# A change to a kernel

A Trainium2 kernel in Tile for eight cores. Each change is traced through the code before it is run; then its result is given, and at the end why.

## The inputs

From the reference program:

~~~python
D_MODEL = 1024
BATCH = 1
SEQ = 1024
DEPTH = 1
DN_HEADS = 8
DN_DK = 128
DN_DV = 128
DN_CONV = 4
DN_CHUNK = 64
DIL_GROUPS = ((128, 1), (512, 4), (2048, 16))
DIL_HEADS = 4
DIL_DH = 128
ATT_BLOCK = 128
NORM_EPS = 1e-6
N_DIL = len(DIL_GROUPS)
DN_QK_W = DN_HEADS * DN_DK
DN_V_W = DN_HEADS * DN_DV
DIL_W = DIL_HEADS * DIL_DH
PROJ_SIZES = (DN_QK_W, DN_QK_W, DN_V_W, DN_V_W, DN_HEADS, DN_HEADS,
              N_DIL * DIL_W, N_DIL * DIL_W, N_DIL * DIL_W, DIL_W, D_MODEL, D_MODEL)
PROJ_W = sum(PROJ_SIZES)
kernel_name = "hybrid_deltanet_dilated_alibi_block"
_drawn_inputs = setup_float32
def setup_float32(seed: int = 0) -> dict:
    key = jax.random.key(0)
    ks = jax.random.split(key, 12)
    f32 = jnp.float32
    x = jax.random.normal(ks[0], (BATCH, SEQ, D_MODEL), f32)
    norm_w = 1.0 + 0.01 * jax.random.normal(ks[1], (DEPTH, D_MODEL), f32)
    w_in = jax.random.normal(ks[2], (DEPTH, D_MODEL, PROJ_W), f32) * D_MODEL ** -0.5
    conv_w = jax.random.normal(ks[3], (DEPTH, DN_CONV, 2 * DN_QK_W + DN_V_W), f32) * DN_CONV ** -0.5
    a_log = jnp.log(jax.random.uniform(ks[4], (DEPTH, DN_HEADS), f32, 1.0, 16.0))
    dt = jnp.exp(jax.random.uniform(ks[5], (DEPTH, DN_HEADS), f32, np.log(1e-3), np.log(1e-1)))
    dt_bias = dt + jnp.log(-jnp.expm1(-dt))
    dn_norm_w = 1.0 + 0.01 * jax.random.normal(ks[6], (DEPTH, DN_DV), f32)
    w_o_dn = jax.random.normal(ks[7], (DEPTH, DN_V_W, D_MODEL), f32) * DN_V_W ** -0.5
    w_o_dil = jax.random.normal(ks[8], (DEPTH, DIL_W, D_MODEL), f32) * DIL_W ** -0.5
    w_out = jax.random.normal(ks[9], (DEPTH, D_MODEL, D_MODEL), f32) * D_MODEL ** -0.5
    final_norm_w = 1.0 + 0.01 * jax.random.normal(ks[10], (D_MODEL,), f32)
    return {"x": x, "norm_w": norm_w, "w_in": w_in, "conv_w": conv_w, "a_log": a_log,
            "dt_bias": dt_bias, "dn_norm_w": dn_norm_w, "w_o_dn": w_o_dn, "w_o_dil": w_o_dil,
            "w_out": w_out, "final_norm_w": final_norm_w}
def setup_float32(seed=0):
    import zlib
    import numpy as np
    out = dict(_drawn_inputs(seed))
    spreads = {}
    factors = {'norm_w': 8.0, 'dn_norm_w': 8.0, 'final_norm_w': 5.84}
    for name, (base, spread) in spreads.items():
        noise = np.random.default_rng([zlib.crc32(name.encode()), seed]).standard_normal(out[name].shape)
        drawn = base * np.exp(spread * noise) if base else spread * noise
        out[name] = __import__('jax').numpy.asarray(drawn.astype(out[name].dtype))
    for name, factor in factors.items():
        out[name] = (out[name] * factor).astype(out[name].dtype)
    return out
def setup_inputs():
    return {k: jnp.asarray(v).astype(jnp.bfloat16) for k, v in setup_float32(0).items()}
~~~

## The kernel

This version passes the check below. Parts that the changes do not touch are left out, as marked.

~~~python
import numpy as np
import concourse.bass as bass
from concourse import mybir
BF = mybir.dt.bfloat16
F32 = mybir.dt.float32
F16 = mybir.dt.float16
ACTF = mybir.ActivationFunctionType
ALU = mybir.AluOpType
AX = mybir.AxisListType
EPS = 1e-6
C_QA, C_KA, C_VA, C_ZA, C_BA = 0, 1024, 2048, 3072, 4096
C_QB, C_KB, C_VB, C_ZB, C_GA, C_GB = 4112, 5648, 7184, 8720, 9232, 10256
LEVELS = (2, 4, 8, 16, 32, 64)
def input_shard_spec():
    return {"x": (None, ("core_a", "core_b", "hbm"), None)}
def _tables():
    import ml_dtypes
    bf = ml_dtypes.bfloat16
    t = np.arange(128)
    ident = np.eye(128, dtype=np.float32)
    minc = (t[:, None] <= t[None, :]).astype(np.float32)
    msx = (t[:, None] > t[None, :]).astype(np.float32)
# ... lines 23 to 28 left out
    for b in (1,) + LEVELS:
        i, j = t[:, None], t[None, :]
        lv.append(((i // (2 * b) == j // (2 * b)) & ((i // b) % 2 == 1) & ((j // b) % 2 == 0)).astype(np.uint16))
    cols = [lv[0]]
    for b, m in zip(LEVELS, lv[1:]):
        odd = np.arange(128).reshape(-1, 2, b)[:, 1].reshape(-1)
        cols.append(np.tile(m.T[:, odd], (1, 4)))
    masks = np.concatenate(cols, axis=1).astype(np.uint16)
    BIG = 1e30
    L = np.arange(128)
    d0 = np.zeros((2, 2, 128, 1152), np.float32)
    for par in range(2):
        base = np.array([2 * a + p for p in (par, 1 - par) for a in range(2)])
        k0 = (base[:, None] + 4 * np.arange(128)[None, :]).reshape(-1)
        k1 = np.concatenate([k0 + 512, (base[:, None] + 4 * np.arange(96, 128)[None, :]).reshape(-1)])
        for a in range(2):
            r = par + 2 * a
            dA = (r + 4 * L)[:, None] - k0[None, :]
            dB = (r + 4 * L + 512)[:, None] - k1[None, :]
            d = np.concatenate([dA, dB], axis=1)
            d0[par, a] = np.where((d >= 0) & (d <= 128), d, BIG)
    def g1(lq, lk):
        d = lq[:, None] - lk[None, :]
        return np.where((d >= 0) & (d <= 128), d, BIG)
    def g2(lq, lk):
        d = lq[:, None] - lk[None, :]
        ok = (d >= 0) & (d % 4 == 0) & (d // 4 <= 128)
        return np.where(ok, d // 4, BIG)
# ... lines 57 to 65 left out
def kernel(tc, ins, outs):
# ... lines 67 to 75 left out
    sl_d = nc.inline_tensor(slopes_np, "c_sl")
    pid = nc.partition_id()
    hd = nc.snap(pid // 2)
    par = nc.snap(pid % 2)
    NL = 1 + len(LEVELS)
    import contextlib
    es = contextlib.ExitStack()
    with es:
        const = es.enter_context(tc.sbuf_pool(name="const", bufs=1))
        big = es.enter_context(tc.sbuf_pool(name="big", bufs=1))
# ... lines 86 to 90 left out
        def PA(shape, dt=F32):
            return psA.tile(shape, dt, name="pa", tag="pa")
        def PB(shape, dt=F32):
            return psB.tile(shape, dt, name="pb", tag="pb")
        def PC(shape, dt=F32):
            return psC.tile(shape, dt, name="pc", tag="pc")
        xs = const.tile([128, 1024], BF, name="xs")
        sq = const.tile([128, 640], BF, name="sq")
        sqf = const.tile([128, 256], F32, name="sqf")
        mk = const.tile([128, 128 + (NL - 1) * 256], mybir.dt.uint16, name="mk")
        nw8 = const.tile([8, 128], BF, name="nw8")
        def load_cols(t, col, ks=slice(0, 8), eng=nc.sync):
            eng.dma_start(out=t, in_=w_in.rearrange("(k p) c -> p k c", p=128)[:, ks, col])
        dnww = big.tile([128, 4, 8, 128], BF, name="dnww", tag="dnw")
        wk_a, wv_a, wq_a, wz_a = (dnww[:, i] for i in range(4))
        wba = const.tile([128, 8, 16], BF, name="wba")
        cw = const.tile([128, 3, 4], BF, name="cw")
        hp = const.tile([128, 2], BF, name="hp")
        dnw = const.tile([128, 1], BF, name="dnw_")
        warm = const.tile([128, 1], F32, name="warm")
        XH = 640
        nc.sync.dma_start(out=xs[:, 0:XH], in_=x[:, 0:XH])
        nc.sync.dma_start(out=xs[:, XH:1024], in_=x[:, XH:1024])
        nc.vector.memset(warm[:], 0.0)
        nc.scalar.activation(warm[:], warm[:], ACTF.Softplus)
        nc.sync.dma_start(out=sq[:, 0:256], in_=sq_d[:, 0:256])
        nc.sync.dma_start(out=nw8[:], in_=ins["norm_w"][0].rearrange("(k p) -> k p", p=128))
        load_cols(wk_a, bass.ds(C_KA + pid * 128, 128))
        load_cols(wv_a[:, 0:4], bass.ds(C_VA + pid * 128, 128), slice(0, 4))
        def load_cw(i):
            nc.sync.dma_start(out=cw[:, i, :], in_=ins["conv_w"][0].rearrange("j c -> c j")[bass.ds(pid * 128 + i * 1024, 128), :])
        load_cw(1)
        attw = big.tile([128, 10, 8, 128], BF, name="attw", tag="attw")
        d0 = const.tile([128, 2, 1152], BF, name="d0")
        d12 = const.tile([128, 768], BF, name="d12")
        slope = const.tile([128, 3], F32, name="slope")
        def loads():
            load_cols(wba[:], slice(C_BA, C_BA + 16))
            nc.sync.dma_start(out=hp[:, 0:1], in_=ins["a_log"][0:1, bass.ds(pid, 1)].to_broadcast([128, 1]))
            nc.sync.dma_start(out=hp[:, 1:2], in_=ins["dt_bias"][0:1, bass.ds(pid, 1)].to_broadcast([128, 1]))
            load_cols(wv_a[:, 4:8], bass.ds(C_VA + pid * 128, 128), slice(4, 8))
            nc.sync.dma_start(out=sq[:, 256:640], in_=sq_d[:, 256:640])
            nc.sync.dma_start(out=sqf[:], in_=sqf_d[:, :])
            load_cw(2)
            load_cw(0)
            nc.sync.dma_start(out=dnw[:], in_=ins["dn_norm_w"].rearrange("o c -> c o"))
            nc.sync.dma_start(out=mk[:], in_=mk_d[:, :])
            load_cols(wq_a, bass.ds(C_QA + pid * 128, 128))
            load_cols(attw[:, 3], bass.ds(C_KB + hd * 128, 128))
            load_cols(attw[:, 6], bass.ds(C_VB + hd * 128, 128))
            load_cols(attw[:, 0], bass.ds(C_QB + hd * 128, 128))
            for g in (1, 2):
                load_cols(attw[:, 3 + g], bass.ds(C_KB + g * 512 + hd * 128, 128))
                load_cols(attw[:, g], bass.ds(C_QB + g * 512 + hd * 128, 128))
            for a in range(2):
                nc.sync.dma_start(out=d0[:, a, :], in_=d0_d[bass.ds(par, 1), a].rearrange("o p f -> (o p) f"))
            nc.sync.dma_start(out=d12[:], in_=d12_d[:, :])
            nc.sync.dma_start(out=slope[:], in_=sl_d[bass.ds(pid, 1)].rearrange("o p f -> (o p) f"))
            for g in (1, 2):
                load_cols(attw[:, 6 + g], bass.ds(C_VB + g * 512 + hd * 128, 128))
            load_cols(attw[:, 9], bass.ds(C_ZB + hd * 128, 128))
            load_cols(wz_a, bass.ds(C_ZA + pid * 128, 128))
        wqb, wkb, wvb, wzb = [attw[:, i] for i in range(3)], [attw[:, 3 + i] for i in range(3)], [attw[:, 6 + i] for i in range(3)], attw[:, 9]
        perm, ident, minc, msx, cmask = (sq[:, i * 128:(i + 1) * 128] for i in range(5))
        mincf, permTf = sqf[:, 0:128], sqf[:, 128:256]
        lvm = [mk[:, 0:128].unsqueeze(1).to_broadcast([128, 4, 128])] + [mk[:, 128 + i * 256:384 + i * 256] for i in range(NL - 1)]
        uk = wk.tile([128, 1032], BF, name="u", tag="u")
        uv = wk.tile([128, 1032], BF, name="u", tag="u")
        nc.gpsimd.memset(uk[:, 0:8], 0.0)
        nc.gpsimd.memset(uv[:, 0:8], 0.0)
        mh = const.tile([128, 16], F32, name="mh")
        nc.gpsimd.memset(mh[:], -0.5)
        wpow = const.tile([128, 1], F32, name="wpow")
        nc.gpsimd.memset(wpow[:], 1.0)
        nc.gpsimd.tensor_tensor(out=wpow[:], in0=wpow[:], in1=mh[:, 0:1], op=ALU.pow)
        ones = const.tile([128, 128], BF, name="ones")
        nc.gpsimd.memset(ones[:], 1.0)
        onesf = const.tile([128, 128], F32, name="onesf")
        nc.gpsimd.memset(onesf[:], 1.0)
        id16 = const.tile([128, 128], F16, name="id16")
        identb = ident.unsqueeze(1).to_broadcast([128, 4, 128])
        Tb = [big.tile([128, 4, 128], BF, name=f"Tb{hf}") for hf in range(2)]
        Qb = [[big.tile([128, 4, 128], BF, name=f"Qb{hf}_{i}") for i in range(NL - 1)] for hf in range(2)]
        def after(inst, prev):
            tc.add_manual_dep(inst.ins, prev.ins.name, mybir.DependencyInfo(mybir.DependencyClass.NoSync, mybir.DependencyReason.DATA), reason="order")
            return inst
        def rsqrt(dst, src, n):
            return nc.gpsimd.tensor_tensor(out=dst, in0=src, in1=mh[:, 0:n], op=ALU.pow)
        me = big.tile([128, 8, 128], F16, name="me")
        hT = big.tile([128, 8, 8, 128], F16, name="hT", tag="hT")
        def hs(k, hf):
            return hT[:, hf * 4:hf * 4 + 4, k, :]
        def v4(p):
            return p[:].rearrange("p (n t) -> p n t", n=4)
        nwf = const.tile([128, 8], F32, name="nwf")
        wz = const.tile([128, 512], BF, name="wz")
        nc.vector.memset(wz[:], 0.0)
        junkA = wk.tile([128, 1024], BF, name="junkA", tag="t2k")
        junkD = wk.tile([128, 1024], BF, name="junkD", tag="t2k")
        ss = const.tile([128, 3], F32, name="ss")
        rs = const.tile([128, 1], F32, name="rs")
        dgn = const.tile([128, 128], F16, name="dgn")
        def turn(j):
            pt = (PB if j % 2 == 0 else PC)([128, 2, 128])
            for k2 in range(2):
                k = 2 * j + k2
                nc.tensor.matmul(pt[:, k2, :], xs[:, k * 128:(k + 1) * 128], dgn[:], start=True, stop=True)
            return pt
        def evac(j, pt):
            if j % 2:
                for k2 in range(2):
                    k = 2 * j + k2
                    nc.scalar.activation(me[:, k, :], pt[:, k2, :], ACTF.Copy, scale=nwf[:, k:k + 1])
            else:
                nc.vector.tensor_tensor(out=me[:, 2 * j:2 * j + 2, :], in0=pt[:], in1=nwf[:, 2 * j:2 * j + 2].unsqueeze(2).to_broadcast([128, 2, 128]), op=ALU.mult)
        def idle(n, cols=512):
            for i in range(n):
                nc.tensor.matmul(pw[:, 0:cols], wz[:, 0:128], wz[:, 0:cols], start=True, stop=True)
        wbas = const.tile([128, 8, 2], BF, name="wbas")
        hpf = const.tile([128, 2], F32, name="hpf")
        ea = const.tile([128, 1], F32, name="ea")
        def conv(u, idx, dve=(), prev=None):
            acc = []
            last_i = None
            for hf in range(2):
                a = wk.tile([128, 512], F32, name="cacc", bufs=4)
                for i in range(4):
                    o = 5 + i + hf * 512
                    w = cwf[:, idx, i:i + 1]
                    if hf in dve:
                        if i == 0:
                            after(nc.vector.tensor_scalar(out=a[:], in0=u[:, o:o + 512], scalar1=w, scalar2=None, op0=ALU.mult), prev)
                        else:
                            nc.vector.scalar_tensor_tensor(out=a[:], in0=u[:, o:o + 512], scalar=w, in1=a[:], op0=ALU.mult, op1=ALU.add)
                        continue
                    m = a if i == 0 else wk.tile([128, 512], F32, name="cm", bufs=1)
                    last_i = nc.gpsimd.tensor_tensor(out=m[:], in0=u[:, o:o + 512], in1=w.to_broadcast([128, 512]), op=ALU.mult)
                    if i:
                        last_i = nc.gpsimd.tensor_tensor(out=a[:], in0=a[:], in1=m[:], op=ALU.add)
                acc.append(a)
            return acc, last_i
        def silu(acc, name, prev):
            s = big.tile([128, 1024], BF, name=f"s_{name}")
            for hf in range(2):
                th = wk.tile([128, 512], BF, name="th")
                after(nc.scalar.activation(th[:], acc[hf][:], ACTF.Tanh), prev[0])
                after(nc.vector.scalar_tensor_tensor(out=s[:, hf * 512:(hf + 1) * 512], in0=th[:], scalar=1.0, in1=acc[hf][:], op0=ALU.add, op1=ALU.mult), prev[1])
            return s
        def sumsq(s):
            s2 = wk.tile([128, 1024], BF, name="s2", tag="hx")
            p = PB([128, 8])
            for n in range(8):
                if n % 4 == 0:
                    nc.scalar.activation(s2[:, n * 128:n * 128 + 512], s[:, n * 128:n * 128 + 512], ACTF.Square)
                nc.tensor.matmul(p[:, n:n + 1], s2[:, n * 128:(n + 1) * 128], ones[:, 0:1], start=True, stop=True)
            return p
        def uview(u, hf):
            return u[:, 8 + hf * 512:520 + hf * 512].rearrange("p (n l c) -> p n l c", n=4, c=4)
        def cview(p):
            return p[:].rearrange("p (n c l) -> p n l c", n=4, c=4)
        kT = big.tile([128, 1024], BF, name="s_k")
        def kconv(hf):
            p = PA([128, 512])
            for i in range(4):
                o = 5 + i + hf * 512
                nc.tensor.matmul(p[:], dg[:, i, :], uk[:, o:o + 512], start=(i == 0), stop=(i == 3))
            return p, wk.tile([128, 512], BF, name="th")
        def ktanh(c):
            nc.scalar.activation(c[1][:], c[0][:], ACTF.Tanh)
        def ksilu(hf, p, th):
            nc.vector.scalar_tensor_tensor(out=kT[:, hf * 512:(hf + 1) * 512], in0=th[:], scalar=1.0, in1=p[:], op0=ALU.add, op1=ALU.mult)
        bap = const.tile([128, 8], F32, name="bap")
        beta = const.tile([128, 8], F32, name="beta")
        sp = const.tile([128, 8], F32, name="sp")
        nea = const.tile([128, 1], F32, name="nea")
        spb = sp[:].unsqueeze(2).to_broadcast([128, 8, 128])
        msg = big.tile([128, 8, 128], BF, name="msg")
        gam = big.tile([128, 8, 128], BF, name="gam")
        s2 = wk.tile([128, 1024], BF, name="s2", tag="hx")
        ssk = const.tile([128, 8], F32, name="ssk")
        cc_ = const.tile([128, 8], F32, name="cc_")
        NN = big.tile([128, 8, 128], BF, name="NN")
        cwf = const.tile([128, 3, 4], F32, name="cwf")
        dg = const.tile([128, 4, 128], BF, name="dg")
        U = [None, None]
        fills = Tb + Qb[0] + Qb[1]
        def fill(n):
            for t_ in fills[:n]:
                nc.vector.tensor_copy(out=t_[:], in_=identb)
            del fills[:n]
        def gamma_mm(hf):
            sl = slice(hf * 4, hf * 4 + 4)
            p = PB([128, 4, 128])
            nc.tensor.matmul(p[:], minc, msg[:, sl, :], start=True, stop=True)
            return p
        def kscale(hf):
            sl = slice(hf * 4, hf * 4 + 4)
            p = PC([128, 4])
            for n in range(4):
                nc.tensor.matmul(p[:, n:n + 1], s2[:, hf * 512 + n * 128:hf * 512 + (n + 1) * 128], ones[:, 0:1], start=True, stop=True)
            nc.vector.tensor_scalar(out=ssk[:, sl], in0=p[:], scalar1=EPS, scalar2=None, op0=ALU.add)
            rk2 = sm.tile([128, 4], F32, name="rk2")
            nc.vector.reciprocal(rk2[:], ssk[:, sl])
            nc.vector.scalar_tensor_tensor(out=cc_[:, sl], in0=rk2[:], scalar=-1.0, in1=beta[:, sl], op0=ALU.mult, op1=ALU.mult)
        def kk(hf):
            p = PC([128, 4, 128])
            for c in range(4):
                ts = slice((hf * 4 + c) * 128, (hf * 4 + c + 1) * 128)
                nc.tensor.matmul(p[:, c, :], kT[:, ts], kT[:, ts], start=True, stop=True)
            return p
        def tbase(hf, p):
            for c in range(4):
                n = hf * 4 + c
                nc.vector.scalar_tensor_tensor(out=NN[:, n, :], in0=p[:, c, :], scalar=cc_[:, n:n + 1], in1=gam[:, n, :], op0=ALU.mult, op1=ALU.mult)
            nc.vector.copy_predicated(out=Tb[hf][:], mask=lvm[0], data=NN[:, hf * 4:hf * 4 + 4, :])
        def ubase(hf):
            p = PB([128, 4, 128], BF)
            for c in range(4):
                nc.tensor.transpose(p[:, c, :], Tb[hf][:, c, :], ident)
            u = big.tile([128, 4, 128], BF, name=f"U{hf}")
            nc.scalar.copy(u[:], p[:])
            U[hf] = u
        def half(ap, b, par_):
            return ap.rearrange("p c (k e b) -> p (c k) e b", e=2, b=b)[:, :, par_, :]
        def halfc(ap, c, b, par_):
            return ap[:, c, :].rearrange("p (k e b) -> p k e b", e=2, b=b)[:, :, par_, :]
        def level(i, hf, part):
# ... lines 318 to 320 left out
            if part == 0:
                p = PB([128, 256])
                for c in range(4):
                    nc.tensor.matmul(p[:, c * 64:(c + 1) * 64].rearrange("p (k b) -> p k b", **sh), NN[:, hf * 4 + c, :], halfc(u, c, b, 1), start=True, stop=True)
                r_ = nc.vector.copy_predicated(out=half(q_[:], b, 1), mask=lvm[i].rearrange("p (k b) -> p k b", b=b), data=p[:].rearrange("p (k b) -> p k b", b=b))
                return r_
            p = PB([128, 256])
            for c in range(4):
                nc.tensor.matmul(p[:, c * 64:(c + 1) * 64].rearrange("p (k b) -> p k b", **sh), t[:, c, :], halfc(q_, c, b, 1), start=True, stop=True)
            tl_a = nc.scalar.copy(half(u[:], b, 1), p[:].rearrange("p (k b) -> p k b", b=b))
            if i < NL - 1:
                p = PB([128, 256])
                for c in range(4):
                    nc.tensor.matmul(p[:, c * 64:(c + 1) * 64].rearrange("p (k b) -> p k b", **sh), q_[:, c, :], halfc(t, c, b, 0), start=True, stop=True)
                if hf:
                    nc.vector.tensor_copy(out=half(t[:], b, 0), in_=p[:].rearrange("p (k b) -> p k b", b=b))
# ... lines 337 to 339 left out
        kb0 = big.tile([128, 2, 2, 256], F16, name="kb0")
        def kbproj(p, ks):
            for k in ks:
                nc.tensor.matmul(p[:], wkb[0][:, k, :], hTp[:, k].rearrange("p a l -> p (a l)"), start=(k == 0), stop=(k == 7))
        def proj(p, w, hf, ks):
            for k in ks:
                nc.tensor.matmul(v4(p), w[:, k, :], hs(k, hf), start=(k == 0), stop=(k == 7))
        hTp = big.tile([128, 8, 2, 256], F16, name="hTp")
        ET = mybir.EngineType
        syn = const.tile([1, 8, 16], BF, name="syn")
        RG = [list(range(8))]
        with tc.manual_schedule(engines={ET.PE, ET.Activation, ET.DVE, ET.Pool, ET.SP}):
            with tc.collective(replica_groups=RG, shared_outs=[hT[:]], sems=4) as cc:
                pw = psA.tile([128, 512], F32, name="pw", tag="pa")
                idle(7)
                nc.scalar.activation(junkA[:, 0:XH], xs[:, 0:XH], ACTF.Square, accum_out=ss[:, 0:1])
                nc.vector.scalar_tensor_tensor(out=junkD[:, XH:1024], in0=xs[:, XH:1024], scalar=1.0, in1=xs[:, XH:1024], op0=ALU.mult, op1=ALU.mult, accum_out=ss[:, 1:2])
                nc.vector.scalar_tensor_tensor(out=ss[:, 2:3], in0=ss[:, 0:1], scalar=1024 * EPS, in1=ss[:, 1:2], op0=ALU.add, op1=ALU.add)
                rsqrt(rs[:], ss[:, 2:3], 1)
                pn = PB([128, 8])
                nc.tensor.matmul(pn[:], nw8[:], ident[0:8, 0:8], start=True, stop=True)
                nc.vector.tensor_scalar(out=dgn[:], in0=perm, scalar1=rs[:], scalar2=None, op0=ALU.mult)
                nc.vector.tensor_scalar(out=nwf[:], in0=pn[:], scalar1=32.0, scalar2=None, op0=ALU.mult)
                idle(1)
                pt = [turn(j) for j in range(4)]
                for j in range(4):
                    evac(j, pt[j])
                idle(8)
                for j in range(4):
                    cc.remote_dma_broadcast_einops(hT[:, :, 2 * j:2 * j + 2, :].rearrange("p r k t -> p r (k t)"), me[:, 2 * j:2 * j + 2, :].rearrange("p k t -> p (k t)"), remote_sem=cc.sems[j], repeat="R p f -> S p R f")
                nc.gpsimd.tensor_copy(out=wba[:, 0, 0:1], in_=rs[:])
                loads()
                nc.gpsimd.tensor_scalar(out=cwf[:, 1, :], in0=cw[:, 1, :], scalar1=0.5, scalar2=None, op0=ALU.mult)
                for i in range(4):
                    nc.gpsimd.tensor_scalar(out=dg[:, i, :], in0=ident, scalar1=cwf[:, 1, i:i + 1], scalar2=None, op0=ALU.mult)
                nc.gpsimd.tensor_copy(out=id16[:], in_=ident)
                for j in range(4):
                    cc.wait_inc(cc.sems[j], 16, acquire=[hT[:, :, 2 * j:2 * j + 2, :]])
            for k in range(8):
                last_htp = nc.gpsimd.tensor_copy(out=hTp[:, k].rearrange("p a (n l) -> p n a l", n=8), in_=hT[:, :, k, :].rearrange("p n (a q l) -> p q n a l", a=2, q=2)[:, bass.ds(par, 1)].rearrange("p q n a l -> p (q n) a l"))
                if k == 5:
                    nc.gpsimd.tensor_copy(out=wbas[:], in_=wba[:].rearrange("p k (s h) -> p k s h", s=2)[:, :, :, bass.ds(pid, 1)].rearrange("p k s o -> p k (s o)"))
            for i in (2, 0):
                nc.gpsimd.tensor_scalar(out=cwf[:, i, :], in0=cw[:, i, :], scalar1=0.5, scalar2=None, op0=ALU.mult)
            nc.gpsimd.tensor_copy(out=syn[:, 0, :], in_=hTp[0:1, 7, 0, 0:16])
            fill(8)
            pk = [PA([128, 512]) for hf in range(2)]
            pv_ = [PC([128, 512]) for hf in range(2)]
            for j in range(2):
                for w, pp in ((wk_a, pk), (wv_a, pv_)):
                    for hf in range(2):
                        proj(pp[hf], w, hf, range(2 * j, 2 * j + 2))
            proj(pk[0], wk_a, 0, range(4, 8))
            proj(pk[1], wk_a, 1, range(4, 6))
            nc.scalar.copy(uview(uk, 0), cview(pk[0]))
            pba = PC([128, 8, 2])
            for n in range(8):
                for k in range(8):
                    nc.tensor.matmul(pba[:, n, :], hT[:, n, k, :], wbas[:, k, :], start=(k == 0), stop=(k == 7))
            nc.vector.tensor_copy(out=hpf[:], in_=hp[:])
            fill(6)
            nc.scalar.activation(sp[:], pba[:, :, 1], ACTF.Softplus, bias=hpf[:, 1:2])
            nc.vector.tensor_copy(out=bap[:], in_=pba[:, :, 0])
            nc.scalar.activation(ea[:], hpf[:, 0:1], ACTF.Exp)
            c0 = kconv(0)
            proj(pk[1], wk_a, 1, range(6, 8))
            pbe = PB([128, 8])
            nc.tensor.matmul(pbe[:], permTf, bap[:], start=True, stop=True)
            for hf in range(2):
                nc.vector.tensor_tensor(out=msg[:, hf * 4:hf * 4 + 4, :], in0=msx.unsqueeze(1).to_broadcast([128, 4, 128]), in1=spb[:, hf * 4:hf * 4 + 4, :], op=ALU.mult)
            nc.vector.tensor_scalar(out=nea[:], in0=ea[:], scalar1=-1.0, scalar2=None, op0=ALU.mult)
            g0 = gamma_mm(0)
            ktanh(c0)
            proj(pv_[0], wv_a, 0, range(4, 8))
            nc.scalar.activation(beta[:], pbe[:], ACTF.Tanh, scale=0.5)
            nc.vector.tensor_copy(out=uview(uk, 1), in_=cview(pk[1]))
            ksilu(0, *c0)
            nc.vector.tensor_scalar(out=beta[:], in0=beta[:], scalar1=0.5, scalar2=0.5, op0=ALU.mult, op1=ALU.add)
            nc.scalar.activation(gam[:, 0:4, :], g0[:], ACTF.Exp, scale=nea[:])
            nc.scalar.activation(s2[:, 0:512], kT[:, 0:512], ACTF.Square)
            kk0 = kk(0)
            c1 = kconv(1)
            kscale(0)
            nc.scalar.copy(uview(uv, 0), cview(pv_[0]))
            g1 = gamma_mm(1)
            proj(pv_[1], wv_a, 1, range(4, 8))
            pq = [PA([128, 512]) for hf in range(2)]
            nc.scalar.activation(gam[:, 4:8, :], g1[:], ACTF.Exp, scale=nea[:])
            ktanh(c1)
            tbase(0, kk0)
            nc.scalar.copy(uview(uv, 1), cview(pv_[1]))
            proj(pq[0], wq_a, 0, range(8))
            ubase(0)
            ksilu(1, *c1)
            nc.scalar.activation(s2[:, 512:1024], kT[:, 512:1024], ACTF.Square)
            uq = wk.tile([128, 1032], BF, name="u", tag="u")
            nc.gpsimd.memset(uq[:, 0:8], 0.0)
            nc.scalar.copy(uview(uq, 0), cview(pq[0]))
            proj(pq[1], wq_a, 1, range(0, 3))
            level(1, 0, 0)
            kk1 = kk(1)
            kscale(1)
            tbase(1, kk1)
            level(1, 0, 1)
            proj(pq[1], wq_a, 1, range(3, 8))
            level(2, 0, 0)
            nc.scalar.copy(uview(uq, 1), cview(pq[1]))
# ... lines 447 to 457 left out
            nc.scalar.copy(kb0[:, 0].rearrange("p a l -> p (a l)"), pkb[:])
        last_t = [None, None]
        done = {(1, 0, 0), (1, 0, 1), (2, 0, 0), (2, 0, 1), (1, 1, 0), (1, 1, 1), (3, 0, 0), (2, 1, 0)}
        for i in range(1, NL):
# ... lines 462 to 465 left out
        hx = big.tile([128, 8, 2, 64], F16, name="hx", tag="zT")
        for o in range(2):
            after(nc.vector.tensor_copy(out=hx[:, :, o, :].rearrange("p k (a l) -> p k a l", a=2), in_=hTp[:, :, :, 96:128]), last)
        vb0 = big.tile([128, 2, 5, 128], BF, name="vb0")
# ... lines 470 to 478 left out
        rk = const.tile([128, 8], F32, name="rk")
        rsqrt(rk[:], ssk[:], 8)
        br = const.tile([128, 8], F32, name="br")
        after(nc.vector.tensor_tensor(out=br[:], in0=beta[:], in1=rk[:], op=ALU.mult), last)
        va, last_v = conv(uv, 2, (1,), last)
        pg = PB([128, 16])
        nc.tensor.matmul(pg[:, 0:8], mincf, sp[:], start=True, stop=True)
        nc.tensor.matmul(pg[:, 8:16], onesf[:], sp[:], start=True, stop=True)
        gcl = const.tile([128, 16], F32, name="gcl")
        nc.vector.tensor_copy(out=gcl[:], in_=pg[:])
        ee = const.tile([128, 24], F32, name="ee")
        nc.scalar.activation(ee[:, 0:16], gcl[:], ACTF.Exp, scale=nea[:])
        gd = const.tile([128, 8], F32, name="gd")
        nc.vector.tensor_tensor(out=gd[:], in0=gcl[:, 8:16], in1=gcl[:, 0:8], op=ALU.subtract)
        nc.scalar.activation(ee[:, 16:24], gd[:], ACTF.Exp, scale=nea[:])
        ce = const.tile([128, 8], F32, name="ce")
        nc.vector.tensor_tensor(out=ce[:], in0=cc_[:], in1=ee[:, 0:8], op=ALU.mult)
        kw = big.tile([128, 8, 128], BF, name="kw")
        kd = big.tile([128, 8, 128], BF, name="kd")
        pk = PB([128, 8, 128], BF)
        for n in range(8):
            nc.tensor.transpose(pk[:, n, :], kT[:, n * 128:(n + 1) * 128], ident)
        nc.vector.tensor_tensor(out=kw[:], in0=pk[:], in1=ce[:].unsqueeze(2).to_broadcast([128, 8, 128]), op=ALU.mult)
        nc.vector.tensor_tensor(out=kd[:], in0=pk[:], in1=ee[:, 16:24].unsqueeze(2).to_broadcast([128, 8, 128]), op=ALU.mult)
        vT = silu(va, "v", last_t)
        vb = big.tile([128, 8, 128], BF, name="vb", tag="msg")
        pv = PB([128, 8, 128], BF)
        for n in range(8):
            nc.tensor.transpose(pv[:, n, :], vT[:, n * 128:(n + 1) * 128], ident)
        nc.vector.tensor_tensor(out=vb[:], in0=pv[:], in1=br[:].unsqueeze(2).to_broadcast([128, 8, 128]), op=ALU.mult)
        wT = big.tile([128, 8, 128], BF, name="wT", tag="gam")
        uu, mx_ = [], []
        last_wn = []
        for hf in range(2):
            wn = big.tile([128, 4, 128], BF, name=f"wn{hf}", tag=f"Qb{hf}_0")
# ... lines 514 to 517 left out
            u_ = big.tile([128, 4, 128], BF, name=f"uu{hf}", tag=f"Qb{hf}_2")
# ... lines 519 to 523 left out
            m_ = big.tile([128, 4, 128], BF, name=f"mx{hf}", tag=f"Qb{hf}_1")
# ... lines 525 to 534 left out
        Sb = [big.tile([128, 4, 128], BF, name=f"Sb{hf}", tag=f"Qb{hf}_3") for hf in range(2)]
        S32 = None
        for n in range(7):
# ... lines 538 to 540 left out
            S32_n = wk.tile([128, 128], F32, name="S32")
# ... lines 542 to 550 left out
        mg = big.tile([128, 8, 128], BF, name="mg")
        last_mg = after(nc.gpsimd.tensor_tensor(out=mg[:], in0=minc.unsqueeze(1).to_broadcast([128, 8, 128]), in1=spb, op=ALU.mult), last_v)
        from concourse.libnrt import PhysicalAddress, get_dma_mask_from_physical, logical_to_physical_core_id
        RG = [list(range(8))]
        with tc.collective(replica_groups=RG, shared_outs=[kb0[:, 1], vb0[:, 1], syn[:]], sems=3) as cc:
            cc.remote_dma_broadcast_einops(syn[:], ones[0:1, 0:16], remote_sem=cc.sems[2], repeat="R p f -> S p R f")
            for arm in tc.SwitchCoreId([mybir.EngineType.Pool], n=128):
# ... lines 558 to 563 left out
                for sem, t in zip(cc.sems, (kb0, vb0)):
                    cc.wait_inc(sem, bin(get_dma_mask_from_physical(to, src)).count("1"), acquire=[t[:, 1]])
            cc.wait_inc(cc.sems[2], 16, acquire=[syn[:]])
        qa, last_q = conv(uq, 0)
        vx = big.tile([128, 128], BF, name="vx")
        for o in range(2):
            nc.gpsimd.tensor_copy(out=vx[64 * o:64 * o + 64, :], in_=vb0[64 * o:64 * o + 64, o, 4, :])
        wg = [big.tile([128, 8, 1024], BF, name="wga", tag="wga"), big.tile([128, 8, 1024], BF, name="wgb", tag="wgb")]
        fnw = const.tile([128, 1024], BF, name="fnw")
# ... lines 573 to 579 left out
        for g_ in range(3):
# ... lines 581 to 583 left out
            t = big.tile([128, 2, 256], F16, name=f"qb{g_}")
# ... lines 585 to 588 left out
            else:
# ... lines 590 to 592 left out
                t = big.tile([128, 2, 256], F16, name=f"kb{g_}")
                nc.scalar.copy(t[:].rearrange("p a l -> p (a l)"), p[:])
            kb.append(t)
        gamT = big.tile([128, 8, 128], BF, name="gamT", tag="NN")
        eg = big.tile([128, 8, 128], BF, name="eg")
# ... lines 598 to 605 left out
        qT = big.tile([128, 1024], BF, name="s_q")
        qdT = big.tile([128, 1024], BF, name="qdT", tag="s_v")
        for hf in range(2):
            sl = slice(hf * 512, hf * 512 + 512)
            th = wk.tile([128, 512], BF, name="thq")
# ... lines 611 to 619 left out
        def scores(a, B):
            q0, q1, q2 = (qb[i][:, a, B * 128:(B + 1) * 128] for i in range(3))
            n0, nk = (512, 128) if B == 0 else (640, 256)
            W = n0 + 2 * nk
            s = wk.tile([128, 1152], F32, name="s")
# ... lines 625 to 636 left out
            nm = sm.tile([128, 1], F32, name="nm")
            nc.vector.tensor_reduce(out=nm[:], in_=s[:, 0:W], axis=AX.X, op=ALU.max, negate=True)
            pr = wk.tile([128, 1152], F16, name="pr", tag="hx")
            den = sm.tile([128, 1], F32, name="den")
            nc.scalar.activation(pr[:, 0:W], s[:, 0:W], ACTF.Exp, bias=nm[:], accum_out=den[:])
            rd = sm.tile([128, 1], F32, name="rd")
            nc.vector.reciprocal(rd[:], den[:])
            return W, n0, nk, pr, rd
        def values():
            for g_ in (1, 2):
# ... lines 647 to 650 left out
                t = big.tile([128, 4, 128], BF, name=f"vb{g_}")
                nc.scalar.copy(out=t[:], in_=p[:])
                vv.append(t)
            zb = big.tile([128, 4, 128], BF, name="zb")
# ... lines 655 to 658 left out
            th = wk.tile([128, 4, 128], BF, name="th")
# ... lines 660 to 662 left out
        obS = big.tile([128, 8, 2, 32], BF, name="obS")
        def attend(a, B, st):
            W, n0, nk, pr, rd = st
            nb = W // 128
            pT = wk.tile([128, 9, 128], F16, name="pT", tag="t2k")
# ... lines 668 to 681 left out
            ob = sm.tile([128, 128], BF, name="ob")
# ... lines 683 to 688 left out
        qe = const.tile([128, 8], F32, name="qe")
        nc.vector.tensor_scalar(out=qe[:], in0=pq2[:], scalar1=EPS, scalar2=EPS * 128, op0=ALU.add, op1=ALU.mult)
        aq = big.tile([128, 8, 128], BF, name="aq")
# ... lines 692 to 702 left out
        zT = big.tile([128, 1024], BF, name="zT")
        for hf in range(2):
            p = PA([128, 512])
            proj(p, wz_a, hf, range(8))
            th = wk.tile([128, 512], BF, name="th")
            nc.scalar.activation(th[:], p[:], ACTF.Tanh, scale=0.5)
            nc.vector.scalar_tensor_tensor(out=zT[:, hf * 512:hf * 512 + 512], in0=th[:], scalar=1.0, in1=p[:], op0=ALU.add, op1=ALU.mult)
        dnwf = const.tile([128, 1], F32, name="dnwf")
        nc.vector.tensor_scalar(out=dnwf[:], in0=dnw[:], scalar1=0.5, scalar2=None, op0=ALU.mult)
        oaT = big.tile([128, 8, 128], BF, name="oaT", tag="eg")
        def outs1(hf):
# ... lines 714 to 718 left out
            vn = big.tile([128, 4, 128], BF, name=f"vn{hf}", tag=f"Qb{hf}_4")
# ... lines 720 to 726 left out
            so = sm.tile([128, 4], F32, name="so")
            for c in range(4):
                junk2 = sm.tile([128, 128], BF, name="junk2")
                nc.scalar.activation(junk2[:], po[:, c, :], ACTF.Square, accum_out=so[:, c:c + 1])
            mo = sm.tile([128, 4], F32, name="mo")
            nc.vector.scalar_tensor_tensor(out=mo[:], in0=so[:], scalar=1.0 / 128, in1=qe[:, sl], op0=ALU.mult, op1=ALU.add)
            ro = sm.tile([128, 4], F32, name="ro")
            rsqrt(ro[:], mo[:], 4)
            return po, ro
        def outs2(hf, po, ro):
            sl = slice(hf * 4, hf * 4 + 4)
            og = wk.tile([128, 4, 128], BF, name="og", tag="th")
            nc.vector.tensor_tensor(out=og[:], in0=po[:], in1=ro[:].unsqueeze(2).to_broadcast([128, 4, 128]), op=ALU.mult)
            pt = PB([128, 4, 128])
            for c in range(4):
                nc.tensor.matmul(pt[:, c, :], og[:, c, :], perm, start=True, stop=True)
            nc.vector.scalar_tensor_tensor(out=oaT[:, sl, :].rearrange("p n t -> p (n t)"), in0=pt[:].rearrange("p n t -> p (n t)"), scalar=dnwf[:],
                                           in1=zT[:, hf * 512:(hf + 1) * 512], op0=ALU.mult, op1=ALU.mult)
# ... lines 745 to 752 left out
        RG = [list(range(8))]
        oaG = big.tile([128, 8, 128], BF, name="oaG", tag="s_k")
        tile_mesh_alltoall_device(tc, oaG[:], oaT[:], replica_groups=RG)
        attend(1, 1, st3)
        obG = big.tile([128, 8, 64], BF, name="obG")
        tile_mesh_alltoall_device(tc, obG[:], obS[:].rearrange("p s a l -> p s (a l)"), replica_groups=RG)
        wod = big.tile([128, 8, 1024], BF, name="wod", tag="attw")
        nc.sync.dma_start(out=wod[:], in_=ins["w_o_dn"][0].rearrange("(k p) c -> p k c", p=128))
        wol = big.tile([128, 4, 1024], BF, name="wol", tag="dnw")
        nc.sync.dma_start(out=wol[:], in_=ins["w_o_dil"][0].rearrange("(k p) c -> p k c", p=128))
        wou = big.tile([128, 8, 1024], BF, name="wou", tag="hT")
        nc.sync.dma_start(out=wou[:], in_=ins["w_out"][0].rearrange("(k p) c -> p k c", p=128))
        tg = big.tile([128, 16, 128], BF, name="tg", tag="tg")
# ... lines 766 to 773 left out
        ev = big.tile([128, 8, 1024], BF, name="ev", tag="wgb")
        for r in range(1, 8):
            nc.gpsimd.memset(ev[:, r, :], 0.0)
        mT = big.tile([128, 8, 128], BF, name="mT", tag="s_q")
        last_b = None
        for q2_ in range(2):
# ... lines 780 to 787 left out
            m2 = wk.tile([128, 4, 128], F32, name="m2", tag="s")
# ... lines 789 to 795 left out
            m1 = wk.tile([128, 4, 128], F32, name="m1", tag="t2k")
            nc.vector.scalar_tensor_tensor(out=m1[:], in0=tg[:, 8 + q2_ * 4:12 + q2_ * 4, :], scalar=1.0, in1=pb_[:], op0=ALU.add, op1=ALU.mult)
            nc.vector.tensor_tensor(out=mT[:, sl, :], in0=m1[:], in1=m2[:], op=ALU.add)
        xr = big.tile([128, 1024], F32, name="xr", tag="tg")
        xf = big.tile([128, 1024], F32, name="xf", tag="hTp")
        ssx = const.tile([128, 4], F32, name="ssx")
        cs = [slice(0, 384), slice(384, 704), slice(704, 896), slice(896, 1024)]
# ... lines 803 to 807 left out
        sx = sm.tile([128, 3], F32, name="sx")
        for q4, c in enumerate(cs):
            last_xr = nc.vector.scalar_tensor_tensor(out=xr[:, c], in0=pw4[q4][:], scalar=0.5, in1=xs[:, c], op0=ALU.mult, op1=ALU.add)
            n = c.stop - c.start
            if q4 == 3:
                junkD = wk.tile([128, 128], BF, name="junk3", tag="th")
                last_xr = after(nc.vector.scalar_tensor_tensor(out=junkD[:], in0=xr[:, c], scalar=1.0 / 1024, in1=xr[:, c], op0=ALU.mult, op1=ALU.mult, accum_out=ssx[:, 3:4]), last_xr)
            else:
                junk = wk.tile([128, 384], BF, name="junk", tag="t2k")
# ... lines 817 to 825 left out
        rx = sm.tile([128, 1], F32, name="rx")
        nc.scalar.activation(sx[:, 2:3], ssx[:, 2:3], ACTF.Sqrt, bias=sx[:, 1:2])
        after(nc.vector.reciprocal(rx[:], sx[:, 2:3]), last_b)
        y = big.tile([128, 1024], BF, name="y")
        YH = 320
# ... lines 831 to 835 left out
        def parts(r):
            if r == 1:
                return zip(halves, (1, 0))
            if r == 7:
                return zip((slice(0, 2 * YH), slice(2 * YH, 1024)), (7, 8))
            return ((slice(0, 1024), r),)
        with tc.collective(replica_groups=RG, shared_outs=[ev[:]], sems=9) as cc:
            for arm in tc.SwitchCoreId([mybir.EngineType.Pool], n=128):
# ... lines 844 to 850 left out
                else:
                    cc.wait_entry_barrier(synchronizes=[ev[:]])
                    for r in range(1, 8):
                        fr = logical_to_physical_core_id(arm.logical + r, arm.node_id_4)
                        for c, sem in parts(r):
                            cc.wait_inc(cc.sems[sem], bin(get_dma_mask_from_physical(fr, to)).count("1"), acquire=[ev[:, r, c]])
        for c in halves:
            nc.sync.dma_start(out=out[0:128, c], in_=y[:, c])
# ... lines 859 to 862 left out
~~~

## The check

Each version is built for the chip and then run in the instruction-level simulator with its race detector on. The run must end, and the outputs must be finite and agree with the reference within bounds. A version can fail by a data race, a semaphore race, a deadlock, NaN or inf, wrong values, a read of memory that it has not written, or a refusal by the build. The simulator fills memory that was never written with NaN and refuses most reads of bytes that still belong to an earlier tile. Tile gives a tile its slot at its first write; tiles of one tag take their slots in the order in which the code first writes them, while other ready work may be reordered; a deadlock over slots is found when the kernel is built.

## Change 1, to the kernel above

~~~diff
--- before.py
+++ after.py
@@ -113,24 +113,24 @@
         nc.sync.dma_start(out=xs[:, XH:1024], in_=x[:, XH:1024])
         nc.vector.memset(warm[:], 0.0)
         nc.scalar.activation(warm[:], warm[:], ACTF.Softplus)
+        load_cols(wba[:], slice(C_BA, C_BA + 16), eng=nc.scalar)
         nc.sync.dma_start(out=sq[:, 0:256], in_=sq_d[:, 0:256])
         nc.sync.dma_start(out=nw8[:], in_=ins["norm_w"][0].rearrange("(k p) -> k p", p=128))
         load_cols(wk_a, bass.ds(C_KA + pid * 128, 128))
         load_cols(wv_a[:, 0:4], bass.ds(C_VA + pid * 128, 128), slice(0, 4))
         def load_cw(i):
             nc.sync.dma_start(out=cw[:, i, :], in_=ins["conv_w"][0].rearrange("j c -> c j")[bass.ds(pid * 128 + i * 1024, 128), :])
-        load_cw(1)
         attw = big.tile([128, 10, 8, 128], BF, name="attw", tag="attw")
         d0 = const.tile([128, 2, 1152], BF, name="d0")
         d12 = const.tile([128, 768], BF, name="d12")
         slope = const.tile([128, 3], F32, name="slope")
         def loads():
-            load_cols(wba[:], slice(C_BA, C_BA + 16))
             nc.sync.dma_start(out=hp[:, 0:1], in_=ins["a_log"][0:1, bass.ds(pid, 1)].to_broadcast([128, 1]))
             nc.sync.dma_start(out=hp[:, 1:2], in_=ins["dt_bias"][0:1, bass.ds(pid, 1)].to_broadcast([128, 1]))
-            load_cols(wv_a[:, 4:8], bass.ds(C_VA + pid * 128, 128), slice(4, 8))
+            load_cw(1)
             nc.sync.dma_start(out=sq[:, 256:640], in_=sq_d[:, 256:640])
             nc.sync.dma_start(out=sqf[:], in_=sqf_d[:, :])
+            load_cols(wv_a[:, 4:8], bass.ds(C_VA + pid * 128, 128), slice(4, 8))
             load_cw(2)
             load_cw(0)
             nc.sync.dma_start(out=dnw[:], in_=ins["dn_norm_w"].rearrange("o c -> c o"))
@@ -176,8 +176,10 @@
             return inst
         def rsqrt(dst, src, n):
             return nc.gpsimd.tensor_tensor(out=dst, in0=src, in1=mh[:, 0:n], op=ALU.pow)
-        me = big.tile([128, 8, 128], F16, name="me")
-        hT = big.tile([128, 8, 8, 128], F16, name="hT", tag="hT")
+        meR = big.tile([128, 1056], F16, name="me")
+        hR = big.tile([128, 8, 1056], F16, name="hT", tag="hT")
+        me = meR[:, 0:1024].rearrange("p (k t) -> p k t", k=8)
+        hT = hR[:, :, 0:1024].rearrange("p r (k t) -> p r k t", k=8)
         def hs(k, hf):
             return hT[:, hf * 4:hf * 4 + 4, k, :]
         def v4(p):
@@ -206,7 +208,6 @@
         def idle(n, cols=512):
             for i in range(n):
                 nc.tensor.matmul(pw[:, 0:cols], wz[:, 0:128], wz[:, 0:cols], start=True, stop=True)
-        wbas = const.tile([128, 8, 2], BF, name="wbas")
         hpf = const.tile([128, 2], F32, name="hpf")
         ea = const.tile([128, 1], F32, name="ea")
         def conv(u, idx, dve=(), prev=None):
@@ -259,7 +260,7 @@
             nc.scalar.activation(c[1][:], c[0][:], ACTF.Tanh)
         def ksilu(hf, p, th):
             nc.vector.scalar_tensor_tensor(out=kT[:, hf * 512:(hf + 1) * 512], in0=th[:], scalar=1.0, in1=p[:], op0=ALU.add, op1=ALU.mult)
-        bap = const.tile([128, 8], F32, name="bap")
+        bap = const.tile([128, 2, 8], F32, name="bap")
         beta = const.tile([128, 8], F32, name="beta")
         sp = const.tile([128, 8], F32, name="sp")
         nea = const.tile([128, 1], F32, name="nea")
@@ -349,7 +350,7 @@
         syn = const.tile([1, 8, 16], BF, name="syn")
         RG = [list(range(8))]
         with tc.manual_schedule(engines={ET.PE, ET.Activation, ET.DVE, ET.Pool, ET.SP}):
-            with tc.collective(replica_groups=RG, shared_outs=[hT[:]], sems=4) as cc:
+            with tc.collective(replica_groups=RG, shared_outs=[hR[:]], sems=4) as cc:
                 pw = psA.tile([128, 512], F32, name="pw", tag="pa")
                 idle(7)
                 nc.scalar.activation(junkA[:, 0:XH], xs[:, 0:XH], ACTF.Square, accum_out=ss[:, 0:1])
@@ -364,55 +365,59 @@
                 pt = [turn(j) for j in range(4)]
                 for j in range(4):
                     evac(j, pt[j])
-                idle(8)
+                idle(2)
+                pba = PB([128, 16])
+                for k in range(8):
+                    nc.tensor.matmul(pba[:], me[:, k, :], wba[:, k, :], start=(k == 0), stop=(k == 7))
+                nc.vector.tensor_copy(out=meR[:, 1024:1040], in_=pba[:])
+                nc.vector.tensor_tensor(out=meR[:, 1040:1056], in0=pba[:], in1=meR[:, 1024:1040], op=ALU.subtract)
+                idle(6)
+                ends = [256, 512, 768, 1056]
                 for j in range(4):
-                    cc.remote_dma_broadcast_einops(hT[:, :, 2 * j:2 * j + 2, :].rearrange("p r k t -> p r (k t)"), me[:, 2 * j:2 * j + 2, :].rearrange("p k t -> p (k t)"), remote_sem=cc.sems[j], repeat="R p f -> S p R f")
-                nc.gpsimd.tensor_copy(out=wba[:, 0, 0:1], in_=rs[:])
+                    cs = slice(256 * j, ends[j])
+                    cc.remote_dma_broadcast_einops(hR[:, :, cs], meR[:, cs], remote_sem=cc.sems[j], repeat="R p f -> S p R f")
+                nc.gpsimd.tensor_copy(out=hp[:, 0:1], in_=rs[:])
                 loads()
-                nc.gpsimd.tensor_scalar(out=cwf[:, 1, :], in0=cw[:, 1, :], scalar1=0.5, scalar2=None, op0=ALU.mult)
-                for i in range(4):
-                    nc.gpsimd.tensor_scalar(out=dg[:, i, :], in0=ident, scalar1=cwf[:, 1, i:i + 1], scalar2=None, op0=ALU.mult)
                 nc.gpsimd.tensor_copy(out=id16[:], in_=ident)
                 for j in range(4):
-                    cc.wait_inc(cc.sems[j], 16, acquire=[hT[:, :, 2 * j:2 * j + 2, :]])
+                    cc.wait_inc(cc.sems[j], 16, acquire=[hR[:, :, 256 * j:ends[j]]])
             for k in range(8):
                 last_htp = nc.gpsimd.tensor_copy(out=hTp[:, k].rearrange("p a (n l) -> p n a l", n=8), in_=hT[:, :, k, :].rearrange("p n (a q l) -> p q n a l", a=2, q=2)[:, bass.ds(par, 1)].rearrange("p q n a l -> p (q n) a l"))
                 if k == 5:
-                    nc.gpsimd.tensor_copy(out=wbas[:], in_=wba[:].rearrange("p k (s h) -> p k s h", s=2)[:, :, :, bass.ds(pid, 1)].rearrange("p k s o -> p k (s o)"))
+                    for i in range(2):
+                        nc.gpsimd.tensor_tensor(out=bap[:, i], in0=hR[:, :, 1024:1040][:, :, bass.ds(pid + 8 * i, 1)].rearrange("p r o -> p (r o)"), in1=hR[:, :, 1040:1056][:, :, bass.ds(pid + 8 * i, 1)].rearrange("p r o -> p (r o)"), op=ALU.add)
             for i in (2, 0):
                 nc.gpsimd.tensor_scalar(out=cwf[:, i, :], in0=cw[:, i, :], scalar1=0.5, scalar2=None, op0=ALU.mult)
             nc.gpsimd.tensor_copy(out=syn[:, 0, :], in_=hTp[0:1, 7, 0, 0:16])
-            fill(8)
+            fill(14)
+            nc.vector.tensor_copy(out=hpf[:], in_=hp[:])
+            nc.vector.tensor_scalar(out=cwf[:, 1, :], in0=cw[:, 1, :], scalar1=0.5, scalar2=None, op0=ALU.mult)
+            for i in range(4):
+                nc.vector.tensor_scalar(out=dg[:, i, :], in0=ident, scalar1=cwf[:, 1, i:i + 1], scalar2=None, op0=ALU.mult)
             pk = [PA([128, 512]) for hf in range(2)]
             pv_ = [PC([128, 512]) for hf in range(2)]
             for j in range(2):
                 for w, pp in ((wk_a, pk), (wv_a, pv_)):
                     for hf in range(2):
                         proj(pp[hf], w, hf, range(2 * j, 2 * j + 2))
-            proj(pk[0], wk_a, 0, range(4, 8))
+            proj(pk[0], wk_a, 0, range(4, 6))
             proj(pk[1], wk_a, 1, range(4, 6))
+            proj(pk[0], wk_a, 0, range(6, 8))
+            proj(pk[1], wk_a, 1, range(6, 8))
+            nc.scalar.activation(sp[:], bap[:, 1], ACTF.Softplus, bias=hpf[:, 1:2])
+            nc.scalar.activation(ea[:], hpf[:, 0:1], ACTF.Exp)
             nc.scalar.copy(uview(uk, 0), cview(pk[0]))
-            pba = PC([128, 8, 2])
-            for n in range(8):
-                for k in range(8):
-                    nc.tensor.matmul(pba[:, n, :], hT[:, n, k, :], wbas[:, k, :], start=(k == 0), stop=(k == 7))
-            nc.vector.tensor_copy(out=hpf[:], in_=hp[:])
-            fill(6)
-            nc.scalar.activation(sp[:], pba[:, :, 1], ACTF.Softplus, bias=hpf[:, 1:2])
-            nc.vector.tensor_copy(out=bap[:], in_=pba[:, :, 0])
-            nc.scalar.activation(ea[:], hpf[:, 0:1], ACTF.Exp)
-            c0 = kconv(0)
-            proj(pk[1], wk_a, 1, range(6, 8))
             pbe = PB([128, 8])
-            nc.tensor.matmul(pbe[:], permTf, bap[:], start=True, stop=True)
+            nc.tensor.matmul(pbe[:], permTf, bap[:, 0], start=True, stop=True)
             for hf in range(2):
                 nc.vector.tensor_tensor(out=msg[:, hf * 4:hf * 4 + 4, :], in0=msx.unsqueeze(1).to_broadcast([128, 4, 128]), in1=spb[:, hf * 4:hf * 4 + 4, :], op=ALU.mult)
             nc.vector.tensor_scalar(out=nea[:], in0=ea[:], scalar1=-1.0, scalar2=None, op0=ALU.mult)
             g0 = gamma_mm(0)
-            ktanh(c0)
+            c0 = kconv(0)
             proj(pv_[0], wv_a, 0, range(4, 8))
             nc.scalar.activation(beta[:], pbe[:], ACTF.Tanh, scale=0.5)
             nc.vector.tensor_copy(out=uview(uk, 1), in_=cview(pk[1]))
+            ktanh(c0)
             ksilu(0, *c0)
             nc.vector.tensor_scalar(out=beta[:], in0=beta[:], scalar1=0.5, scalar2=0.5, op0=ALU.mult, op1=ALU.add)
             nc.scalar.activation(gam[:, 0:4, :], g0[:], ACTF.Exp, scale=nea[:])
~~~

### Trace

1. The diff in order.
   - `wba` load moves out of `loads()` to the ACT queue. `load_cw(1)` and `wv_a[:, 4:8]` move within the SP loads.
   - `me`/`hT` become views of `meR` [128,1056] and `hR` [128,8,1056], tag `hT`.
   - `wbas` goes, and `bap` becomes [128,2,8].
   - `shared_outs` names `hR`.
   - `pba` becomes a PB tile computed from this core's `me`. Its high and low parts enter columns 1024:1056, and broadcast slices end at 256, 512, 768, 1056.
   - The gate write moves from `wba` to `hp`.
   - `cwf[:,1]` and `dg` move to DVE. The waits acquire `hR`, and Pool builds `bap`.
   - `fill(8)` and `fill(6)` become `fill(14)`. The `pk`, `sp`, `ea`, `kconv(0)` and `ktanh` lines are reordered.

2. Is `wba` loaded before its new, earlier read? `load_cols(wba[:], slice(C_BA, C_BA + 16), eng=nc.scalar)` writes all 8x16 columns. `load_cols` takes `eng`, and ACT may issue a plain DMA. The first reader is `nc.tensor.matmul(pba[:], me[:, k, :], wba[:, k, :]...)`, and Tile puts the DMA completion wait there. The old Pool write into `wba[:, 0, 0:1]` is gone, so nothing overwrites weight data.

3. Does the new gate leave junk in `hp`? `nc.gpsimd.tensor_copy(out=hp[:, 0:1], in_=rs[:])` comes first, then the first line of `loads()` DMAs `a_log` over `hp[:, 0:1]`. The write-after-write dependency holds that DMA for Pool. SP is in the manual schedule, so later loads are issued behind it. `nc.vector.tensor_copy(out=hpf[:], in_=hp[:])` follows in code and reads both loaded columns.

4. Do the views address what the old tiles did?
   - `me[:, k, t]` is `meR` column 128k+t: k=0 gives 0..127, k=3 gives 384..511, k=7 gives 896..1023.
   - `hT[:, r, k, t]` is offset 1056r+128k+t. For r=7, k=7 it ends at 7392+1023=8415, inside 8448.
   - `hs(k, hf)` keeps [128,4,128], with row step 1056 and unit inner step.
   - In the `hTp` copy, q has size 1 after `bass.ds(par, 1)`, so `(q n)` still merges to 8 entries of step 1056.

5. Does the local projection equal the old one? The lhsT `me[:, k, :]` is [128 features, 128 tokens] and the rhs is [128,16], so `pba` is [128 tokens,16]. The first product k=0 has start, k=3 adds, and k=7 stops. That is 64 bytes of one bank with one accumulation group. The old code multiplied `hT[:, n, k, :]`, which is core n's `me`, by the columns `pid` and `pid+8`. Core n now computes all 16 columns for chunk n, so receiver slot r=n holds the same tokens on the same partitions. F16 against BF16 operands match the dtypes of the removed matmul.

6. Is precision lost in transfer? `meR[:, 1024:1040]` takes the F16 rounding, and `meR[:, 1040:1056]` takes `pba` minus that rounding. Pool adds the two into F32 `bap`. The residual restores roughly a second F16 mantissa, far inside the error of the inputs. The subtraction has one PSUM input and one SBUF input, which is legal on VectorE, and both writes go to SBUF. The Trainium skill's VectorE page warns that the pipeline DRAIN does not protect a same-engine read-after-write. The read of `meR[:, 1024:1040]` is a tracked tile dependency, so Tile supplies the wait.

7. Do the broadcasts cover and order these bytes? j=0 sends 0:256, j=1 sends 256:512, j=2 sends 512:768, and j=3 sends 768:1056, which is 288 columns or 576 bytes. The last reads both new writes and is ordered after them. Destination `hR[:, :, cs]` is [128,8,288]. Each semaphore still gets one broadcast and one wait of 16. The j=3 wait acquires 768:1056, the extra bytes included, so Pool reads no unacquired column. All four waits precede the `k` loop.

8. Are the dynamic columns in range? For i=0 the column is pid, 0..7; for i=1 it is pid+8, 8..15, inside a 16-wide slice. [128,8,1] flattens to [128,8], matching `bap[:, i]`. Both operands are SBUF, as Pool requires. Old `(s h)` had s=0 for beta and s=1 for the softplus input. `bap[:, 0]` feeds `pbe` and `bap[:, 1]` feeds `sp`, so the assignment agrees.

9. Could PSUM slots stall? PB writes now run `pn`, `pt[0]`, `pt[2]`, `pba`, `pbe`, g0. `pn` is released by `nwf`, and the even `pt` tiles by DVE evacuations placed ahead of the `pba` matmuls. Those evacuations need nothing from `pba`. `pba` is released by its subtraction. `pt[0]` and `pt[2]` are both written in the code before any evacuation; how many PB slots there are cannot be seen, because pool lines are left out. PC loses a tile; live at `kscale(0)` are `pv_[0]`, `pv_[1]` and `kk0`, the same set as earlier. PA first-write order remains `pk[0]`, `pk[1]`, `c0`, `c1`.

10. Do the manual queues close a cycle?
    - DVE: evacuations, `pba` copy, subtraction, fills, `hpf`, `cwf`, `dg`, then `msg`, `nea`, `uk` half 1, `ksilu`.
    - ACT: `sp`, `ea`, `uk` half 0, `beta`, `ktanh(c0)`, `gam`.
    - PE: `pk` projections, `pbe`, g0, `kconv(0)`, `pv_[0]`.
    - `sp` needs Pool's `bap` and DVE's `hpf`; `msg` needs `sp`; g0 needs `msg`; `kconv(0)` needs `dg` and the ACT copy, both issued earlier. `ktanh` needs `kconv(0)`, and `ksilu` needs `ktanh`. Every edge points back to an earlier line.

11. Are the moved writes complete? `cw[:, 1]` is DMAed in `loads()` before DVE scales it. `dg` reads `ident`, which lies in the early `sq[:, 0:256]` load. Pool scales only `cwf` rows 2 and 0. `kconv(0)` reads columns 5 to 519, covered by the memset 0:8 and half 0. `fills` has 2+6+6=14 tiles, so `fill(14)` writes every one before `ubase` or `level` needs it.

12. Do names or space break? The later `cs` list rebinds a slice used only in the loop. No printed line still uses `wbas`. `hR` grows by 512 bytes per partition to 16896 and `wou` needs 16384, so the shared tag holds both. `meR` grows by 64 and `bap` by 32, and `wbas` returns 32. The total cannot be formed because pool lines are left out.

13. Weighing: no fault was found. The riskiest new access is Pool's read of columns 1024:1056 on every rank. It is closed by `ends = [256, 512, 768, 1056]` together with `acquire=[hR[:, :, 256 * j:ends[j]]]`. Small residual risks are the 576 bytes of extra space and the 288-column broadcast in the builder. The forecast is a pass.

Verdict before the run: it passes the check (chance of passing: 85 in 100).

### Result

The version passed the check.

## Why change 1 passed

A near version produced NaN or inf:

~~~text
concourse.bass_interp.WorkerFailure: Worker process crashed during simulation: 3 (exit code 1), 4 (exit code 1), 6 (exit code 1), 8 (exit code 1)
Worker 3 raised bass_rust.NonfiniteError: me_206 has 50 nan elements, 0.13563368055555555%
(The other workers' errors are in this exception's `raised`, and on stderr.)
~~~

From that version to this one:

~~~diff
--- before.py
+++ after.py
@@ -370,5 +370,6 @@
                 for k in range(8):
                     nc.tensor.matmul(pba[:], me[:, k, :], wba[:, k, :], start=(k == 0), stop=(k == 7))
-                nc.vector.tensor_copy(out=meR[:, 1024:1056].bitcast(F32), in_=pba[:])
+                nc.vector.tensor_copy(out=meR[:, 1024:1040], in_=pba[:])
+                nc.vector.tensor_tensor(out=meR[:, 1040:1056], in0=pba[:], in1=meR[:, 1024:1040], op=ALU.subtract)
                 idle(6)
                 ends = [256, 512, 768, 1056]
@@ -385,5 +386,5 @@
                 if k == 5:
                     for i in range(2):
-                        nc.gpsimd.tensor_copy(out=bap[:, i], in_=hR[:, :, 1024:1056].bitcast(F32)[:, :, bass.ds(pid + 8 * i, 1)].rearrange("p r o -> p (r o)"))
+                        nc.gpsimd.tensor_tensor(out=bap[:, i], in0=hR[:, :, 1024:1040][:, :, bass.ds(pid + 8 * i, 1)].rearrange("p r o -> p (r o)"), in1=hR[:, :, 1040:1056][:, :, bass.ds(pid + 8 * i, 1)].rearrange("p r o -> p (r o)"), op=ALU.add)
             for i in (2, 0):
                 nc.gpsimd.tensor_scalar(out=cwf[:, i, :], in0=cw[:, i, :], scalar1=0.5, scalar2=None, op0=ALU.mult)
~~~

The change sends 16 projection columns with the F16 activations. `me` is an F16 tile, and the extra values sit in its columns 1024:1056.

The near version wrote `meR[:, 1024:1056].bitcast(F32)`: 16 F32 values stored as 32 F16 halves. The low half of an F32 word is arbitrary mantissa bits. Read as F16, a half whose five exponent bits are all ones and whose mantissa is not zero is a NaN. The message reports `me_206 has 50 nan elements`. 128 x 1056 = 135168 elements, and 50 of 36864 is the printed 0.13563...%; 36864 is 128 x 288, exactly the slice 768:1056 that j=3 sends. So the elements tested are those of that broadcast's source, seen as F16.

The passing version stores real F16 numbers: `nc.vector.tensor_copy(out=meR[:, 1024:1040], in_=pba[:])`, then the remainder by `op=ALU.subtract`, and Pool adds the two into F32 `bap`. Every element is finite in the dtype in which it is sent. The rule, that a transfer's source is tested for finiteness in the dtype of the view through which it is read (here F16, since `meR[:, cs]` takes no bitcast), fits the message, which gives the tile and the share but does not name the transfer; the bytes themselves would have been a valid F32 payload.

Arrival is kept by `acquire=[hR[:, :, 256 * j:ends[j]]]`, whose last slice 768:1056 makes Pool's reads of the extra columns wait for the count.

On a chip. No chip run of this version is shown, and a pass in the simulator leaves that open.

The trace in hindsight. Steps 6 and 7 decided it: the split into two F16 parts and the last slice's coverage. Step 6 treated the split only as a matter of precision and did not name its other purpose, finite values in every F16 element sent.

Step 7 says "All four waits precede the `k` loop". By default `wait_inc` executes nothing; the reads of the acquired columns wait for the count. Its conclusion stands, since `hR[:, :, 1024:1040]` and `hR[:, :, 1040:1056]` lie in the acquired 768:1056.

Step 9's slot counts and step 12's space rested on left-out pool lines; the pass settles that the build found room and no slot deadlock.

To carry over. When F32 values travel inside an F16 tile that a collective sends, check that each element is finite in the dtype of the view through which it is read, and that the acquired slice covers the added columns.
